# A change to a kernel

A Trainium2 kernel in Tile. Each change is traced through the code before it is run; then its result is given, and at the end why.

## The inputs

From the reference program:

~~~python
D_MODEL = 2048
BATCH = 1
SEQ = 512
DEPTH = 1
HEAD_DIM = 64
FOX_HEADS = 8
SWA_HEADS = 8
SWA_KV_HEADS = 2
MOBA_HEADS = 8
FOX_WIDTH = FOX_HEADS * HEAD_DIM
SWA_WIDTH = SWA_HEADS * HEAD_DIM
SWA_KV_WIDTH = SWA_KV_HEADS * HEAD_DIM
MOBA_WIDTH = MOBA_HEADS * HEAD_DIM
Q_BLOCK = 128
SWA_WINDOW = 128
MOBA_BLOCK = 256
MOBA_TOPK = 3
MOBA_Q_CHUNK = 64
DEEPNORM_ALPHA = (2.0 * DEPTH) ** 0.25
DEEPNORM_BETA = (8.0 * DEPTH) ** -0.25
LN_EPS = 1e-5
FORGET_BIAS_INIT = 2.0
NEG_INF = -1e30
IN_SEGMENTS = (
    ("fox_q", FOX_WIDTH), ("fox_k", FOX_WIDTH), ("fox_v", FOX_WIDTH), ("fox_z", FOX_WIDTH), ("fox_f", FOX_HEADS),
    ("swa_q", SWA_WIDTH), ("swa_k", SWA_KV_WIDTH), ("swa_v", SWA_KV_WIDTH), ("swa_z", SWA_WIDTH),
    ("moba_q", MOBA_WIDTH), ("moba_k", MOBA_WIDTH), ("moba_v", MOBA_WIDTH), ("moba_z", MOBA_WIDTH),
    ("gate_fox", D_MODEL), ("gate_swa", D_MODEL), ("gate_moba", D_MODEL),
)
N_IN = sum(size for _, size in IN_SEGMENTS)
def setup_inputs(seed: int = 0) -> dict:
    key = jax.random.key(seed)
    ks = jax.random.split(key, 11)
    f32 = jnp.float32
    x = jax.random.normal(ks[0], (BATCH, SEQ, D_MODEL), f32)
    col_scale = jnp.concatenate([jnp.full((size,), DEEPNORM_BETA if name.endswith("_v") else 1.0, f32)
                                 for name, size in IN_SEGMENTS])
    forget_offset = jnp.concatenate([jnp.full((size,), FORGET_BIAS_INIT if name == "fox_f" else 0.0, f32)
                                     for name, size in IN_SEGMENTS])
    w_in = jax.random.normal(ks[1], (DEPTH, D_MODEL, N_IN), f32) * (D_MODEL ** -0.5) * col_scale
    b_in = 0.02 * jax.random.normal(ks[2], (DEPTH, N_IN), f32) + forget_offset
    swa_sinks = 0.5 * jax.random.normal(ks[3], (DEPTH, SWA_HEADS), f32)
    w_branch_fox = jax.random.normal(ks[4], (DEPTH, FOX_WIDTH, D_MODEL), f32) * (FOX_WIDTH ** -0.5) * DEEPNORM_BETA
    w_branch_swa = jax.random.normal(ks[5], (DEPTH, SWA_WIDTH, D_MODEL), f32) * (SWA_WIDTH ** -0.5) * DEEPNORM_BETA
    w_branch_moba = jax.random.normal(ks[6], (DEPTH, MOBA_WIDTH, D_MODEL), f32) * (MOBA_WIDTH ** -0.5) * DEEPNORM_BETA
    w_out = jax.random.normal(ks[7], (DEPTH, D_MODEL, D_MODEL), f32) * (D_MODEL ** -0.5) * DEEPNORM_BETA
    ln_gain = 1.0 + 0.02 * jax.random.normal(ks[8], (DEPTH, D_MODEL), f32)
    ln_bias = 0.02 * jax.random.normal(ks[9], (DEPTH, D_MODEL), f32)
    return {"x": x, "w_in": w_in, "b_in": b_in, "swa_sinks": swa_sinks,
            "w_branch_fox": w_branch_fox, "w_branch_swa": w_branch_swa, "w_branch_moba": w_branch_moba,
            "w_out": w_out, "ln_gain": ln_gain, "ln_bias": ln_bias}
def setup_inputs(seed=0):
    import zlib
    import numpy as np
    out = dict(_drawn_inputs(seed))
    spreads = {}
    factors = {'b_in': 3.101,
     'swa_sinks': 8.0,
     'w_branch_swa': 3.345,
     'w_branch_moba': 2.983,
     'ln_gain': 8.207,
     'ln_bias': 7.974,
     'w_branch_fox': 5.018}
    for name, (base, spread) in spreads.items():
        noise = np.random.default_rng([zlib.crc32(name.encode()), seed]).standard_normal(out[name].shape)
        drawn = base * np.exp(spread * noise) if base else spread * noise
        out[name] = __import__('jax').numpy.asarray(drawn.astype(out[name].dtype))
    for name, factor in factors.items():
        out[name] = (out[name] * factor).astype(out[name].dtype)
    return out
~~~

## The kernel

This version passes the check below. Parts that the changes do not touch are left out, as marked.

~~~python
from contextlib import ExitStack
import concourse.bass as bass
import concourse.tile as tile
from concourse import mybir
from concourse._compat import with_exitstack
from concourse.masks import make_identity
F32 = mybir.dt.float32
F32R = mybir.dt.float32r
AF = mybir.ActivationFunctionType
ALU = mybir.AluOpType
P = 128
S = 512
D = 2048
KD = D // P
NH = 8
HD = 64
# ... lines 17 to 21 left out
SWA_Q, SWA_K, SWA_V, SWA_Z = 2056, 2568, 2696, 2824
MOBA_Q, MOBA_K, MOBA_V, MOBA_Z = 3336, 3848, 4360, 4872
GATES = (5384, 7432, 9480)
def tile_columns():
    cols = []
    for p in range(4):
# ... lines 28 to 39 stand in the diff
)
NV = 324
def weight_stream():
    ids = []
    t = 0
    def proj(n):
        nonlocal t
        for _ in range(n):
            ids.extend(("h", t, c) for c in range(4))
            t += 1
# ... lines 50 to 64 stand in the diff
def hybrid_kernel(ctx: ExitStack, tc: tile.TileContext, a: dict, out: bass.AP):
    nc = tc.nc
# ... lines 67 to 78 stand in the diff
        return psum.tile([P, S], F32, tag="acc", name=name, bufs=3)
    def att_tile(name):
        return psum.tile([P, S], F32, tag="att", name=name, bufs=5)
    def split(raw, hi, lo):
        nc.scalar.activation(hi, raw, AF.Copy)
        nc.vector.tensor_sub(lo, raw, hi.bitcast(F32))
    ids = weight_stream()
    raws, parts = {}, {}
    held = {}
    tasks = {}
    def at(i, order, f, *args):
        tasks.setdefault(i, []).append((order, len(tasks.get(i, ())), f, args))
    def load(j):
        if 2 * j < len(ids) and j not in raws:
            raws[j] = stage.tile([P, 1024], F32, tag="raw", name="raw", bufs=raw_bufs)
            nc.sync.dma_start(raws[j], a["ws"][j])
    def prepare(i):
        if i >= len(ids) or i in parts:
            return None
        load(i // 2)
        raw = raws[i // 2][:, (i % 2) * S:(i % 2 + 1) * S]
        if i in held:
            hi, lo = held[i]
        else:
            hi = stage.tile([P, S], F32R, tag="hi", name="hi")
            lo = stage.tile([P, S], F32R, tag="lo", name="lo")
        parts[i] = (hi, lo)
        nc.scalar.activation(hi, raw, AF.Copy)
        def lower():
            nc.vector.tensor_sub(lo, raw, hi.bitcast(F32))
# ... lines 109 to 125 stand in the diff
        if n == 0:
            nc.sync.dma_start(vraw[n][:, :NV], a["wv"][n][:, :NV])
            load_x(0)
            nc.sync.dma_start(vraw[n][:, NV:2 * NV], a["wv"][n][:, NV:])
        else:
            nc.sync.dma_start(vraw[n][:, :2 * NV], a["wv"][n])
    def prepare_v(n):
        hi = stage.tile([P, S], F32R, tag="hi", name="hi")
        lo = stage.tile([P, S], F32R, tag="lo", name="lo")
        split(vraw[n // 2][:, (n % 2) * NV:(n % 2 + 1) * NV], hi[:, :NV], lo[:, :NV])
        if n == 0:
            for c in (slice(0, 256), slice(256, S)):
                nc.vector.tensor_copy(xh[:, 0, c], xraw[0][:, c])
                nc.vector.tensor_sub(xl[:, 0, c], xraw[0][:, c], xh[:, 0, c].bitcast(F32))
        elif n < KD:
            split(xraw[n], xh[:, n], xl[:, n])
        vparts[n] = (hi, lo)
    load_v(0)
    for k in range(1, 4):
        load_x(k)
    load_v(1)
    load_v(2)
    warm = stage.tile([P, S], F32R, tag="hi", name="warm")
    nc.vector.memset(warm.bitcast(F32), 0.0)
# ... lines 150 to 157 stand in the diff
    nc.gpsimd.affine_select(tri, ones, pattern=[[1, S]], compare_op=ALU.is_ge, fill=0.0, base=0,
                            channel_multiplier=-1)
    causal = const.tile([P, P], F32, name="causal")
    nc.gpsimd.memset(causal, 0.0)
    nc.gpsimd.affine_select(causal, causal, pattern=[[-1, P]], compare_op=ALU.is_ge, fill=8 * NEG, base=0,
                            channel_multiplier=1)
    band = const.tile([P, 256], F32, name="band")
    nc.gpsimd.iota(band, pattern=[[1, 256]], base=-P, channel_multiplier=-1,
                   allow_small_or_imprecise_dtypes=True)
    nc.gpsimd.affine_select(band, band, pattern=[[-1, 256]], compare_op=ALU.is_ge, fill=NEG, base=P,
# ... lines 168 to 182 stand in the diff
                continue
            r = raw[:, c0:c0 + HD * nh].rearrange("p (h d) -> p h d", d=HD)
            nc.scalar.activation(dst[:, st, h0:h0 + nh, :HD], r, AF.Copy)
            nc.vector.tensor_sub(dst[:, st, h0:h0 + nh, HD:], r,
                                 dst[:, st, h0:h0 + nh, :HD].bitcast(F32))
    def forget_bias():
        nlf = const.tile([P, 32], F32, name="nlf")
        fl = flog.rearrange("p a b -> p (a b)")
        t0 = const.tile([P, 32], F32, name="t0")
# ... lines 192 to 208 left out
        n3 = nlf.rearrange("p (a b) -> p a b", b=NH)
        nc.scalar.activation(pair[:, :, :NH], n3, AF.Copy)
        nc.vector.tensor_sub(pair[:, :, 32:32 + NH], n3, pair[:, :, :NH].bitcast(F32))
        return pair
    def running_sum(pair):
        csum = att_tile("csum")
        for st in range(4):
            nc.tensor.matmul(csum[:, st * P:], pair[:, st], tri[:, :S - st * P], start=(st == 0), stop=(st == 3))
        rows = work.tile([P, S], F32, tag="tmp", name="rows")
# ... lines 218 to 252 stand in the diff
            qs = work.tile([P, S], F32R, tag="qs", name="qs", bufs=3)
            nc.scalar.activation(qs[halves[e]], acc[halves[e]], AF.Identity, bias=bT[halves[e], t:t + 1])
            res.append(qs)
    def q_lower(acc, t, res):
        for e, qs in enumerate(res):
            mine, other = halves[e], halves[1 - e]
            nc.vector.scalar_tensor_tensor(qs[other], acc[mine], bT[mine, t:t + 1], qs[mine].bitcast(F32),
                                           op0=ALU.add, op1=ALU.subtract)
    def k_upper(acc, t, res):
        for e in range(2):
            kh = work.tile([P, S], F32R, tag="kh", name="kh", bufs=3)
            for o in halves:
                nc.scalar.activation(kh[o], acc[halves[e]], AF.Identity, bias=bT[halves[e], t:t + 1])
            res.append((kh, work.tile([P, S], F32R, tag="kl", name="kl", bufs=3)))
    def k_lower(acc, t, res):
        for e, (kh, kl) in enumerate(res):
            mine = halves[e]
            for o in halves:
# ... lines 271 to 283 stand in the diff
            nc.sync.dma_start(row, a["scratch"][h:h + 1].to_broadcast([P, S]))
            return
        w = 256 if kind == "swa" else S
        env["table"] = work.tile([P, S], F32, tag="T", name="table")
        nc.gpsimd.tensor_scalar(env["table"][:, :w], band if kind == "swa" else dist_env["dist"],
                                2.0 ** (-(h + 1)), 8.0, op0=ALU.mult, op1=ALU.mult)
    def unit_scores(kind, h, i, env, u):
        if i == 0:
            env["pth"] = work.tile([P, 13, P], F32R, tag="pth", name="pth")
            env["ptl"] = work.tile([P, 13, P], F32R, tag="ptl", name="ptl")
# ... lines 294 to 296 left out
        qs, (kh, kl) = env["q"][env["e"]], env["k"][env["g"]]
# ... lines 298 to 306 left out
        st = work.tile([P, 4], F32, tag="st", name="st", bufs=4)
# ... lines 308 to 326 left out
        full, st = u["full"], u["st"]
# ... lines 328 to 331 left out
        lt, st = u["lt"], u["st"]
# ... lines 333 to 346 left out
    def head_values(kind, h, env):
        o = env["o"] = att_tile("o")
        for kb in range(4):
            q1 = min(kb + 2, 4) if kind == "swa" else 4
            cell = 2 * kb if kind == "swa" else 4 * kb
            for m, pp in enumerate((env["pth"], env["ptl"])):
                nc.tensor.matmul(o[:, kb * P:q1 * P], env["v"][:, kb, env["vh"]], pp[:, cell:cell + q1 - kb],
                                 start=(kb == 0 and m == 0), stop=(kb == 3 and m == 1), skip_group_check=True)
    def head_low(kind, h, env):
        mine = halves[env["e"]]
# ... lines 357 to 365 stand in the diff
        for e in range(2):
            h = 2 * p + e
            g = p // 2 if kind == "swa" else e
            env = {"q": q, "k": k, "z": z, "v": v, "vh": g if kind == "swa" else h, "e": e, "g": g}
            first = base + int(4 * e * spacing)
            at(first - (4 if kind == "fox" else 0), 0, table_for, kind, h, env)
            for i in range(4):
                s = base + int((4 * e + i) * spacing)
                u = {}
                a_ = (kind, h, i, env, u)
                at(s, 8, unit_scores, *a_)
                at(s + 1, 0, unit_max, *a_)
                at(s + 1, 5, unit_exp, *a_)
                at(s + 2, 1, unit_norm, *a_)
                at(s + 3, 8, unit_turn, *a_)
                at(s + 4, 1, unit_upper, *a_)
                at(s + 4, 6, unit_lower, *a_)
            at(s + 6, 8, head_values, kind, h, env)
            at(s + 7, 2, head_low, kind, h, env)
            at(s + 7, 7, head_out, kind, h, env)
        return s + 7
    where = {}
    for i, (kind, t, c) in enumerate(ids):
# ... lines 389 to 391 left out
        _, t, c = ids[i]
        if c == 0:
            accs[t] = acc_tile(f"h{t}")
        hi, lo = parts.pop(i)
# ... lines 396 to 404 left out
    def mv_step(i):
        _, hf, g = ids[i]
        if g == 0:
            mv_acc[hf] = [acc_tile(f"mv{hf}{j}") for j in range(2)]
        hi, lo = parts.pop(i)
        for j in range(2):
            k, cc = 2 * g + j, slice(j * 256, (j + 1) * 256)
            for st in range(4):
                o = mv_acc[hf][st // 2][:, (st % 2) * 256:(st % 2 + 1) * 256]
                lx = slice(st * P, (st + 1) * P)
                nc.tensor.matmul(o, xh[:, k, lx], hi[:, cc], start=(k == 0 and st % 2 == 0), stop=False,
                                 skip_group_check=True)
                nc.tensor.matmul(o, xl[:, k, lx], hi[:, cc], start=False, stop=False, skip_group_check=True)
                nc.tensor.matmul(o, xh[:, k, lx], lo[:, cc], start=False, stop=(k == KD - 1),
                                 skip_group_check=True)
        if g == 6:
            mv_acc["b", hf] = work.tile([P, S], F32, tag="T", name="vbm")[:, :256]
            nc.sync.dma_start(mv_acc["b", hf], a["bm"][hf:hf + 1].to_broadcast([P, 256]))
        if g == 7:
            for st in range(4):
                at(i + 1 + st // 2, 3, mv_evac, hf, st)
    vm = {}
    def mv_evac(hf, st):
        if hf == 0 and st == 0:
            vm["v"] = const.tile([P, 4, NH, P], F32R, tag="v", name="vmoba")
        raw = work.tile([P, S], F32, tag="tmp", name="mraw")
        nc.vector.tensor_add(raw[:, :256], mv_acc[hf][st // 2][:, (st % 2) * 256:(st % 2 + 1) * 256],
                             mv_acc["b", hf])
        r = raw[:, :256].rearrange("p (h d) -> p h d", d=HD)
        d = vm["v"][:, st, 4 * hf:4 * hf + 4]
        nc.scalar.activation(d[:, :, :HD], r, AF.Copy)
        nc.vector.tensor_sub(d[:, :, HD:], r, d[:, :, :HD].bitcast(F32))
    def evac(t, res, *steps):
        ends[t] = [(*x, res) for x in steps]
# ... lines 439 to 444 stand in the diff
        q, k, z = [], [], []
        evac(t, q, *Q)
        evac(t + 1, k, *K)
        evac(t + 2, z, *Z)
        plan_pair("fox", p, where["h", t + 1] + 3 + 4, 1.5, q, k, z, vfox)
        t += 3
# ... lines 451 to 462 stand in the diff
    dist_env = {}
    def make_dist():
        dist = work.tile([P, S], F32, tag="row", name="dist")
        nc.gpsimd.iota(dist, pattern=[[1, S]], base=-384, channel_multiplier=-1,
                       allow_small_or_imprecise_dtypes=True)
        nc.gpsimd.affine_select(dist, dist, pattern=[[-1, S]], compare_op=ALU.is_ge, fill=NEG, base=384,
                                channel_multiplier=1)
        dist_env["dist"] = dist
    at(where["h", t], 0, make_dist)
    for p in range(4):
# ... lines 473 to 482 stand in the diff
    def open_mix():
        att_ctx.close()
        mix = box["mix"] = mix_ctx.enter_context(tc.tile_pool(name="mix", bufs=1))
        box["ozh"] = mix.tile([P, 12, S], F32R, name="ozh")
# ... lines 487 to 532 stand in the diff
        last = box["last"] = ctx.enter_context(tc.tile_pool(name="last", bufs=1))
        for st in range(4):
            zr.append(last.tile([P, D], F32, name=f"z{st}"))
            nc.gpsimd.dma_start(zr[st], a["xn"][st])
            stats.append(last.tile([P, 5 if st == 3 else 4, 6], F32, name=f"stats{st}"))
        for n in ("ln_gain", "ln_bias"):
            box[n] = last.tile([P, D], F32, name=n)
            nc.gpsimd.dma_start(box[n], a[n].to_broadcast([P, D]))
        box["eps"] = last.tile([P, 1], F32, name="epst")
# ... lines 542 to 544 left out
    oacc = {}
    def out_mm(st, k, hi, lo, half=None):
        sl = slice(st * P, (st + 1) * P)
        o = oacc[st]
        if half is not None:
            cs = slice(half * 256, (half + 1) * 256)
            o, hi, lo = oacc[3 + half][:, :256], hi[:, cs], lo[:, cs]
        nc.tensor.matmul(o, yb["h"][:, k, sl], hi, start=(k == 0), stop=False)
        nc.tensor.matmul(o, yb["l"][:, k, sl], hi, start=False, stop=False)
        nc.tensor.matmul(o, yb["h"][:, k, sl], lo, start=False, stop=(k == KD - 1))
    def residual(ec, st, acc):
        z = zr[st][:, ec * S:(ec + 1) * S]
        nc.vector.scalar_tensor_tensor(z, z, ALPHA, acc, op0=ALU.mult, op1=ALU.add)
        nc.vector.bn_stats(stats[st][:, ec], z)
    def out_step(i):
        _, ec, k = ids[i]
        if k == 0:
            for st in range(4):
                oacc[st] = acc_tile(f"o{ec}{st}") if ec % 2 == 0 and st < 3 else att_tile(f"o{ec}{st}")
            if ec == 3:
                oacc[4] = acc_tile("o34")
        if ec == 3 and k >= 8:
            return
        hi, lo = parts.pop(i)
        for st in range(3 if ec == 3 else 4):
            out_mm(st, k, hi, lo)
        if ec == 3:
            out_mm(3, k, hi, lo, 0)
            out_mm(3, k, hi, lo, 1)
        if k == KD - 1:
            for st in range(4):
                at(i + 1, 1, residual, ec, st, oacc[st])
    def norm(st, middle=None):
        last = st == 3
        cut = 1536 if last else 1024
        mv = box["last"].tile([P, 5], F32, tag="mv", name="mv", bufs=2)
        nc.vector.bn_aggr(mv[:, 0:2], stats[st].rearrange("p a b -> p (a b)"))
        nc.scalar.activation(mv[:, 2:3], mv[:, 1:2], AF.Sqrt, bias=box["eps"])
        g, b, z, rows = box["ln_gain"], box["ln_bias"], zr[st], out[st * P:(st + 1) * P]
        def first(cs):
            nc.vector.scalar_tensor_tensor(z[:, cs], z[:, cs], mv[:, 0:1], g[:, cs], op0=ALU.subtract, op1=ALU.mult)
        def second(cs):
            nc.vector.scalar_tensor_tensor(z[:, cs], z[:, cs], mv[:, 3:4], b[:, cs], op0=ALU.mult, op1=ALU.add)
# ... lines 588 to 607 left out
                second(cs)
            nc.sync.dma_start(rows[:, :2 * S], z[:, :2 * S])
            for cs in left[2:]:
                second(cs)
        if last:
# ... lines 613 to 634 stand in the diff
        lower = prepare(i + 2)
        if lower:
            at(i, 2, lower)
        step[ids[i][0]](i)
        for _, _, f, args in sorted(tasks.pop(i, ()), key=lambda x: x[:2]):
            f(*args)
    first = where["o", 3] + 8
# ... lines 642 to 645 left out
    for st in range(3):
# ... lines 647 to 657 left out
def kernel(x, w_in, b_in, swa_sinks, w_branch_fox, w_branch_swa, w_branch_moba, w_out, ln_gain, ln_bias):
# ... lines 659 to 662 left out
    cols = tile_columns()
    arrays = {}
    def put(name, v):
        arrays[name] = np.ascontiguousarray(v)
    put("xT", x.T.reshape(KD, P, S))
    put("xn", x.reshape(4, P, D))
    wb = np.stack([np.asarray(v)[0] for v in (w_branch_fox, w_branch_swa, w_branch_moba)])
    wo = np.asarray(w_out)[0]
    def block(kind, t, c):
        if kind == "h":
            v = w[c * S:(c + 1) * S, cols[t]:cols[t] + P].reshape(4, P, P)
        elif kind == "v":
# ... lines 675 to 687 stand in the diff
    put("bv", np.stack([np.concatenate([b[c:c + m] for c, m in segs]) for segs in V_CHUNKS]))
    put("bm", b[MOBA_V:MOBA_V + 512].reshape(2, 256))
    put("sinks", np.asarray(swa_sinks))
    put("ln_gain", np.asarray(ln_gain))
    put("ln_bias", np.asarray(ln_bias))
# ... lines 693 to 698 stand in the diff
    r = run_bass_kernel_spmd(nc, [{f"in_{n}": v for n, v in arrays.items()}], core_ids=[0])
    return r.results[0]["out"].reshape(1, S, D)
~~~

## The check

Each version is built for the chip and then run in the instruction-level simulator with its race detector on. The run must end, and the outputs must be finite and agree with the reference within bounds. A version can fail by a data race, a semaphore race, a deadlock, NaN or inf, wrong values, a read of memory that it has not written, or a refusal by the build. The simulator fills memory that was never written with NaN and refuses most reads of bytes that still belong to an earlier tile. Tile gives a tile its slot at its first write; tiles of one tag take their slots in the order in which the code first writes them, while other ready work may be reordered; a deadlock over slots is found when the kernel is built.

## Change 1, to the kernel above

~~~diff
--- before.py
+++ after.py
@@ -28,12 +28,16 @@
         cols += [FOX_Q + P * p, FOX_K + P * p, FOX_Z + P * p]
     cols.append(SWA_K)
     for p in range(4):
-        cols += [SWA_Q + P * p, SWA_Z + P * p]
+        cols.append(SWA_Q + P * p)
     for p in range(4):
-        cols += [MOBA_Q + P * p, MOBA_K + P * p, MOBA_Z + P * p]
-    for dt in range(KD):
-        cols += [g + P * dt for g in GATES]
+        cols += [MOBA_Q + P * p, MOBA_K + P * p, SWA_Z + P * p]
+    for p in range(4):
+        cols.append(MOBA_Z + P * p)
     return cols
+PRODUCTS = ((1, "alpha", "a11", "a"), (6, "beta", "s2", "a"), (2, "alpha", "a12", "d"), (7, "beta", "s3", "b"),
+            (5, "gamma", "s1", "b"), (4, "beta", "a22", "d"), (3, "gamma", "s4", "c"))
+GROUPS = [(b, half) for half in range(2) for b in range(3)]
+QUADS = {"a": (0, 0), "b": (0, 1), "c": (1, 1), "d": (1, 0)}
 V_CHUNKS = (
     ((FOX_V, 320), (FOX_F, 4)),
     ((FOX_V + 320, 192), (SWA_V, 128), (FOX_F + 4, 4)),
@@ -50,15 +54,12 @@
     proj(12)
     proj(1)
     for p in range(4):
-        proj(2)
+        proj(1)
         if p % 2 == 1:
             ids.extend(("v", p // 2, g) for g in range(8))
-    proj(12)
-    proj(3)
-    for dt in range(KD):
-        if dt + 1 < KD:
-            proj(3)
-        ids.extend(("b", dt, b) for b in range(3))
+    proj(16)
+    for g in range(12):
+        ids.extend(("b", g, kt) for kt in range(4))
     ids.extend(("o", ec, k) for ec in range(4) for k in range(KD))
     return ids
 @with_exitstack
@@ -67,12 +68,17 @@
     ctx.enter_context(nc.allow_low_precision("float32 operands split exactly into float32r parts"))
     PS = bass.MemoryType.PSUM
     psum = ctx.enter_context(tc.tile_pool(name="psum", bufs=1, space=PS))
+    keep = ctx.enter_context(tc.tile_pool(name="keep", bufs=1))
+    bT = keep.tile([P, 64], F32, name="bT")
+    xh = keep.tile([P, KD, S], F32R, tag="bigh", name="xh")
+    xl = keep.tile([P, KD, S], F32R, tag="bigl", name="xl")
     stage = ctx.enter_context(tc.tile_pool(name="stage", bufs=3))
-    ozy = ctx.enter_context(tc.tile_pool(name="ozy", bufs=12))
-    keep = ctx.enter_context(tc.tile_pool(name="keep", bufs=1))
-    att_ctx = ExitStack()
-    const = att_ctx.enter_context(tc.tile_pool(name="const", bufs=1))
-    work = att_ctx.enter_context(tc.tile_pool(name="work", bufs=2))
+    ident = stage.tile([P, P], F32, name="ident", bufs=1)
+    gate_ctx = ExitStack()
+    sums = gate_ctx.enter_context(tc.tile_pool(name="sums", bufs=1))
+    post = gate_ctx.enter_context(tc.tile_pool(name="post", bufs=2))
+    x_ctx = ExitStack()
+    xin = x_ctx.enter_context(tc.tile_pool(name="xin", bufs=1))
     ctx.enter_context(tc.manual_schedule())
     raw_bufs = 4
     def acc_tile(name):
@@ -109,17 +115,11 @@
             for d in range(1, raw_bufs):
                 load(i // 2 + d)
         return lower
-    bT = keep.tile([P, 81], F32, name="bT")
-    xh = keep.tile([P, KD, S], F32R, tag="bigh", name="xh")
-    xl = keep.tile([P, KD, S], F32R, tag="bigl", name="xl")
-    sinkc = const.tile([P, NH], F32, name="sinkc")
-    nsink = const.tile([P, NH], F32, name="nsink")
-    vfox = const.tile([P, 4, NH, P], F32R, tag="v", name="vfox")
-    vswa = const.tile([P, 4, 2, P], F32R, name="vswa")
-    flog = const.tile([P, 4, NH], F32, name="flog")
+    sh = sums.tile([P, 8, 768], F32R, name="sh")
+    sl = sums.tile([P, 8, 768], F32R, name="sl")
     xraw, vraw, vparts = {}, {}, {}
     def load_x(k):
-        xraw[k] = ozy.tile([P, S], F32, tag="ozy", name="xraw")
+        xraw[k] = xin.tile([P, S], F32, tag="x", name="xraw", bufs=16)
         nc.sync.dma_start(xraw[k], a["xT"][k])
     def load_v(n):
         vraw[n] = stage.tile([P, 1024], F32, tag="raw", name="rawv", bufs=raw_bufs)
@@ -150,8 +150,241 @@
     wacc = att_tile("warm")
     for n in range(WARM):
         nc.tensor.matmul(wacc, warm[:, :P], warm, start=True, stop=True)
-    ident = const.tile([P, P], F32, name="ident")
     make_identity(nc, ident)
+    nc.gpsimd.dma_start(bT, a["bT"])
+    vb = [post.tile([P, S], F32, tag="bias", name=f"vb{j}")[:, :NV] for j in range(2)]
+    for j in range(2):
+        nc.gpsimd.dma_start(vb[j], a["bv"][j:j + 1].to_broadcast([P, NV]))
+    vacc = [[acc_tile(f"va{i}") for i in range(3)] + [att_tile("va3")], None]
+    def v_evac(ps, st):
+        raw = post.tile([P, S], F32, tag="c", name="vout")[:, :NV]
+        nc.vector.tensor_add(raw, vacc[ps][st][:, :NV], vb[ps])
+        nc.scalar.dma_start(a["vs"][ps, :, st], raw)
+    s1raw = []
+    lo2, hi2 = slice(0, 256), slice(256, 512)
+    def x_sums(g):
+        e, o = xraw[2 * g], xraw[2 * g + 1]
+        if g % 2 == 0:
+            s1raw.append(post.tile([P, S], F32, tag="pu"[g // 4], name="s1raw"))
+        s1 = s1raw[g // 2][:, (g % 2) * 256:(g % 2 + 1) * 256]
+        t = xin.tile([P, 768], F32, tag="t", name="xsum", bufs=2)
+        nc.gpsimd.tensor_tensor(out=s1, in0=e[:, hi2], in1=o[:, hi2], op=ALU.add)
+        nc.gpsimd.tensor_tensor(out=t[:, 0:256], in0=s1, in1=e[:, lo2], op=ALU.subtract)
+        nc.gpsimd.tensor_tensor(out=t[:, 256:512], in0=e[:, lo2], in1=e[:, hi2], op=ALU.subtract)
+        nc.gpsimd.tensor_tensor(out=t[:, 512:768], in0=o[:, lo2], in1=t[:, 0:256], op=ALU.subtract)
+        return t
+    def x_sums_split(g, t):
+        split(t, sh[:, g], sl[:, g])
+    def s1_split(g):
+        s1 = s1raw[g // 2][:, (g % 2) * 256:(g % 2 + 1) * 256]
+        split(s1, xh[:, 2 * g, hi2], xl[:, 2 * g, hi2])
+    def v_step(n):
+        ps, k = divmod(n, KD)
+        wh, wl = (v[:, :NV] for v in vparts.pop(n))
+        for st in range(4):
+            o = vacc[ps][st][:, :NV]
+            lx = slice(st * P, (st + 1) * P)
+            nc.tensor.matmul(o, xh[:, k, lx], wh, start=(k == 0), stop=False)
+            nc.tensor.matmul(o, xl[:, k, lx], wh, start=False, stop=False)
+            nc.tensor.matmul(o, xh[:, k, lx], wl, start=False, stop=(k == KD - 1))
+    for n in range(2):
+        prepare_v(n)
+    pend = {}
+    gate_loads = {}
+    for n in range(2 * KD):
+        if n + 4 < KD:
+            load_x(n + 4)
+        if n % 2 == 0 and n // 2 + 3 < KD:
+            load_v(n // 2 + 3)
+        if n + 2 < 2 * KD:
+            prepare_v(n + 2)
+        if n == KD:
+            vacc[1] = [att_tile(f"vc{i}") for i in range(4)]
+        if KD - 1 <= n < KD + 7:
+            pend[n] = x_sums(n - KD + 1)
+        v_step(n)
+        if KD <= n < KD + 8:
+            x_sums_split(n - KD, pend[n - 1])
+        if n >= KD + 2 and n % 2 == 0:
+            s1_split((n - KD - 2) // 2)
+        if KD + 1 <= n < KD + 5:
+            v_evac(0, n - KD - 1)
+    x_ctx.close()
+    rawp = gate_ctx.enter_context(tc.tile_pool(name="rawp", bufs=4))
+    raw_of = {}
+    def load_gate(sc, q, blk):
+        if sc >= len(GROUPS):
+            return
+        if q == "c":
+            r = stage.tile([P, 1024], F32, tag="raw", name="rawc", bufs=raw_bufs)
+        else:
+            r = rawp.tile([P, 1024], F32, tag=q, name="raw" + q)
+        raw_of[sc, q, blk] = r
+        nc.sync.dma_start(r, a["wa"][(sc * 4 + "abcd".index(q)) * 4 + blk])
+    def stationary(name, g):
+        if name == "a11":
+            return xh[:, 2 * g, lo2], xl[:, 2 * g, lo2]
+        if name == "a12":
+            return xh[:, 2 * g + 1, lo2], xl[:, 2 * g + 1, lo2]
+        if name == "a22":
+            return xh[:, 2 * g + 1, hi2], xl[:, 2 * g + 1, hi2]
+        if name == "s1":
+            return xh[:, 2 * g, hi2], xl[:, 2 * g, hi2]
+        c = slice(256 * "234".index(name[1]), 256 * "234".index(name[1]) + 256)
+        return sh[:, g, c], sl[:, g, c]
+    gparts = {}
+    def gate_prepare(n):
+        sc, m = divmod(n, 56)
+        prod, g = PRODUCTS[m // 8], m % 8
+        raw = raw_of[sc, prod[3], g // 2][:, (g % 2) * S:(g % 2 + 1) * S]
+        hi = stage.tile([P, S], F32R, tag="hi", name="ghi")
+        lo = stage.tile([P, S], F32R, tag="lo", name="glo")
+        split(raw, hi, lo)
+        gparts[n] = (hi, lo)
+    def combine(sc, out, x, y, blk, op):
+        o, p, q = (raw_of[sc, k, blk] for k in (out, x, y))
+        nc.vector.tensor_tensor(out=o, in0=p, in1=q, op=op)
+    COMBINE = {}
+    for blk in range(4):
+        COMBINE[2 * blk] = ("b", "c", "b", blk, ALU.subtract)
+        COMBINE[7 + 2 * blk] = ("a", "b", "a", blk, ALU.add)
+        COMBINE[26 + 2 * blk] = ("b", "c", "a", blk, ALU.subtract)
+        COMBINE[35 + 2 * blk] = ("d", "d", "a", blk, ALU.subtract)
+    LOADS = {}
+    for blk in range(4):
+        LOADS.setdefault(35 + 2 * blk, []).append(("b", blk))
+        LOADS.setdefault(36 + 2 * blk, []).append(("a", blk))
+        LOADS.setdefault(43 + 2 * blk, []).append(("d", blk))
+        LOADS.setdefault(50 + 2 * blk, []).append(("c", blk))
+    sums_of, evs = {}, {}
+    def bank(sc, name, u):
+        if (sc, name, u) not in sums_of:
+            first = (name, u) in (("alpha", 0), ("alpha", 1), ("beta", 0))
+            sums_of[sc, name, u] = (acc_tile if first else att_tile)(f"{name}{u}")
+        return sums_of[sc, name, u]
+    def gate_step(n):
+        sc, m = divmod(n, 56)
+        (p, name, st, _), g = PRODUCTS[m // 8], m % 8
+        (sth, stl), (hi, lo) = stationary(st, g), gparts.pop(n)
+        first, last = p in (1, 6, 5) and g == 0, p in (2, 4, 3) and g == 7
+        for u in range(2):
+            o, us = bank(sc, name, u), slice(u * P, (u + 1) * P)
+            nc.tensor.matmul(o, sth[:, us], hi, start=first, stop=False, skip_group_check=True)
+            nc.tensor.matmul(o, stl[:, us], hi, start=False, stop=False, skip_group_check=True)
+            nc.tensor.matmul(o, sth[:, us], lo, start=False, stop=last, skip_group_check=True)
+    def post_tile(sc, name, tag, u):
+        evs[sc, name, u] = post.tile([P, S], F32, tag=tag, name=name)
+        return evs[sc, name, u]
+    def finish(sc, t, i, n, u):
+        b, half = GROUPS[sc]
+        nc.gpsimd.tensor_tensor(out=t, in0=t, in1=evs[sc, "bias", n], op=ALU.add)
+        def rest():
+            nc.scalar.activation(t, t, AF.Sigmoid)
+            nc.scalar.dma_start(a["sigs"][(b * 4 + 2 * half + n) * 4 + 2 * i + u], t)
+        return rest
+    def gate_post(sc, m):
+        out = []
+        if m == 6:
+            for n in range(2):
+                evs[sc, "bias", n] = post.tile([P, S], F32, tag="bias", name="gbias")
+                nc.gpsimd.dma_start(evs[sc, "bias", n], a["bg"][2 * sc + n:2 * sc + n + 1].to_broadcast([P, S]))
+        elif m in (7, 8):
+            u = m - 7
+            nc.scalar.activation(post_tile(sc, "p1", "p", u), bank(sc, "alpha", u), AF.Copy)
+        elif m in (15, 16):
+            u = m - 15
+            nc.vector.tensor_add(post_tile(sc, "u2", "u", u), bank(sc, "beta", u), evs[sc, "p1", u])
+        elif m in (23, 24):
+            u = m - 23
+            nc.scalar.activation(post_tile(sc, "c11", "c", u), bank(sc, "alpha", u), AF.Copy)
+            out.append(finish(sc, evs[sc, "c11", u], 0, 0, u))
+        elif m in (31, 32):
+            u = m - 31
+            nc.vector.tensor_add(post_tile(sc, "u3", "c", u), bank(sc, "beta", u), evs[sc, "p1", u])
+        elif m in (39, 40):
+            u = m - 39
+            t = evs[sc, "u3", u]
+            nc.vector.tensor_add(t, bank(sc, "gamma", u), t)
+            out.append(finish(sc, t, 1, 1, u))
+        elif m in (47, 48):
+            u = m - 47
+            t = evs[sc, "p1", u]
+            nc.vector.tensor_add(t, bank(sc, "beta", u), t)
+            out.append(finish(sc, t, 1, 0, u))
+        elif m in (55, 56):
+            u = m - 55
+            t = evs[sc, "u2", u]
+            nc.vector.tensor_add(t, bank(sc, "gamma", u), t)
+            out.append(finish(sc, t, 0, 1, u))
+        return out
+    for q in "abcd":
+        for blk in range(4):
+            load_gate(0, q, blk)
+    items = 56 * len(GROUPS)
+    later = {}
+    xback = []
+    def x_back_load():
+        for r in range(2):
+            xback.append(rawp.tile([P, 1024], F32, tag="b", name="xback"))
+            nc.sync.dma_start(xback[r], a["xe"][r])
+    def x_back(r):
+        src = xback[r].rearrange("p (g c) -> p g c", c=256)
+        dst = [v.rearrange("p (g e) c -> p g e c", e=2)[:, 4 * r:4 * r + 4, 0, hi2] for v in (xh, xl)]
+        split(src, *dst)
+    def gate_ahead(n):
+        if n >= items:
+            if n - items < 2:
+                prepare(n - items)()
+            return
+        sc, m = divmod(n, 56)
+        if m in COMBINE:
+            combine(sc, *COMBINE[m])
+        gate_prepare(n)
+        for q, blk in LOADS.get(m, ()):
+            load_gate(sc + 1, q, blk)
+        for q, blk in LOADS.get(m + 56, ()):
+            load_gate(sc, q, blk)
+    gate_ahead(0)
+    gate_ahead(1)
+    for n in range(items):
+        sc, m = divmod(n, 56)
+        gate_ahead(n + 2)
+        gate_step(n)
+        if n < 4:
+            v_evac(1, n)
+        if n == 0:
+            s1_split(7)
+        for f in later.pop(n, ()):
+            f()
+        if m == 0 and sc:
+            later.setdefault(n + 3, []).extend(gate_post(sc - 1, 56))
+        later.setdefault(n + 3, []).extend(gate_post(sc, m))
+        if sc == len(GROUPS) - 1:
+            if m == 42:
+                x_back_load()
+            if m in (50, 52):
+                x_back((m - 50) // 2)
+    tail = gate_post(len(GROUPS) - 1, 56)
+    for n in sorted(later):
+        for f in later[n]:
+            f()
+    for f in tail:
+        f()
+    gate_ctx.close()
+    ozy = ctx.enter_context(tc.tile_pool(name="ozy", bufs=12))
+    att_ctx = ExitStack()
+    work = att_ctx.enter_context(tc.tile_pool(name="work", bufs=2))
+    const = att_ctx.enter_context(tc.tile_pool(name="const", bufs=1))
+    vfox = const.tile([P, 4, NH, P], F32R, tag="v", name="vfox")
+    vswa = const.tile([P, 4, 2, P], F32R, name="vswa")
+    flog = const.tile([P, 4, NH], F32, name="flog")
+    sinkc = const.tile([P, NH], F32, name="sinkc")
+    nsink = const.tile([P, NH], F32, name="nsink")
+    vld = [work.tile([P, 4, NV], F32, tag="pth", name=f"vld{j}") for j in range(2)]
+    for j in range(2):
+        nc.sync.dma_start(vld[j], a["vs"][j])
+    nc.gpsimd.dma_start(sinkc, a["sinks"].to_broadcast([P, NH]))
+    nc.vector.tensor_scalar(nsink, sinkc, -1.0, None, op0=ALU.mult)
     ones = work.tile([P, S], F32, tag="L", name="ones", bufs=3)
     nc.gpsimd.memset(ones, 8.0)
     tri = work.tile([P, S], F32R, tag="L", name="tri", bufs=3)
@@ -168,15 +401,8 @@
                             channel_multiplier=1)
     nc.gpsimd.affine_select(band, band, pattern=[[1, 256]], compare_op=ALU.is_ge, fill=NEG, base=-1,
                             channel_multiplier=-1)
-    nc.gpsimd.dma_start(bT, a["bT"])
-    nc.gpsimd.dma_start(sinkc, a["sinks"].to_broadcast([P, NH]))
-    vb = [work.tile([P, S], F32, tag="T", name=f"vb{j}")[:, :NV] for j in range(2)]
-    for j in range(2):
-        nc.gpsimd.dma_start(vb[j], a["bv"][j:j + 1].to_broadcast([P, NV]))
-    vacc = [[acc_tile(f"va{i}") for i in range(3)] + [att_tile("va3")], None]
-    def v_evac(ps, st, dests):
-        raw = work.tile([P, S], F32, tag="tmp", name="vraw")
-        nc.vector.tensor_add(raw[:, :NV], vacc[ps][st][:, :NV], vb[ps])
+    def v_split(ps, st, dests):
+        raw = vld[ps][:, st]
         for dst, h0, nh, c0 in dests:
             if dst is flog:
                 nc.gpsimd.tensor_copy(flog[:, st, h0:h0 + nh], raw[:, c0:c0 + nh])
@@ -218,35 +444,8 @@
         nc.scalar.activation(rows[:NH], csum[32:32 + NH], AF.Copy)
         nc.vector.tensor_add(rows[:NH], csum[:NH], rows[:NH])
         nc.sync.dma_start(a["scratch"], rows[:NH])
-    def v_step(n):
-        ps, k = divmod(n, KD)
-        wh, wl = (v[:, :NV] for v in vparts.pop(n))
-        for st in range(4):
-            o = vacc[ps][st][:, :NV]
-            lx = slice(st * P, (st + 1) * P)
-            nc.tensor.matmul(o, xh[:, k, lx], wh, start=(k == 0), stop=False)
-            nc.tensor.matmul(o, xl[:, k, lx], wh, start=False, stop=False)
-            nc.tensor.matmul(o, xh[:, k, lx], wl, start=False, stop=(k == KD - 1))
     fox_dests = ([(vfox, 0, 5, 0), (flog, 0, 4, 320)],
                  [(vfox, 5, 3, 0), (vswa, 0, 2, 192), (flog, 4, 4, 320)])
-    for n in range(2):
-        prepare_v(n)
-    for n in range(2 * KD):
-        if n + 4 < KD:
-            load_x(n + 4)
-        if n % 2 == 0 and n // 2 + 3 < KD:
-            load_v(n // 2 + 3)
-        if n + 2 < 2 * KD:
-            prepare_v(n + 2)
-        else:
-            prepare(n + 2 - 2 * KD)()
-        if n == KD:
-            vacc[1] = [att_tile(f"vc{i}") for i in range(4)]
-        v_step(n)
-        if n == 4:
-            nc.vector.tensor_scalar(nsink, sinkc, -1.0, None, op0=ALU.mult)
-        if KD + 1 <= n < KD + 5:
-            v_evac(0, n - KD - 1, fox_dests[0])
     halves = (slice(0, HD), slice(HD, P))
     def q_upper(acc, t, res):
         for e in range(2):
@@ -271,13 +470,21 @@
                 nc.vector.scalar_tensor_tensor(kl[o], acc[mine], bT[mine, t:t + 1], kh[mine].bitcast(F32),
                                                op0=ALU.add, op1=ALU.subtract)
     def z_gate(acc, t, res):
-        sg = keep.tile([P, S], F32, tag="sig", name="sg", bufs=3)
+        sg = ozy.tile([P, S], F32, tag="sig", name="sg", bufs=3)
         nc.scalar.activation(sg, acc, AF.Sigmoid, bias=bT[:, t:t + 1])
         res.append(sg)
     def z_silu(acc, t, res):
         ot = ozy.tile([P, S], F32, tag="ozy", name="ot")
         nc.vector.scalar_tensor_tensor(ot, acc, bT[:, t:t + 1], res[0], op0=ALU.add, op1=ALU.mult)
         res[0] = ot
+    def late_gate(acc, t, res):
+        sg = ozy.tile([P, S], F32, tag="sig", name="sg", bufs=3)
+        nc.scalar.activation(sg, acc, AF.Sigmoid, bias=bT[:, t:t + 1])
+        res.append(sg)
+    def late_silu(acc, t, res):
+        ot, sg = res
+        nc.vector.scalar_tensor_tensor(sg, acc, bT[:, t:t + 1], sg, op0=ALU.add, op1=ALU.mult)
+        nc.gpsimd.tensor_tensor(out=ot, in0=ot, in1=sg, op=ALU.mult)
     def table_for(kind, h, env):
         if kind == "fox":
             row = env["table"] = work.tile([P, S], F32, tag="row", name="row")
@@ -357,9 +564,15 @@
         env["t"] = work.tile([P, S], F32, tag="tmp", name="otmp")
         nc.scalar.activation(env["t"][mine], env["o"][HD:], AF.Copy)
     def head_out(kind, h, env):
-        mine, o, ot, t = halves[env["e"]], env["o"], env["z"][0], env["t"]
-        nc.vector.tensor_add(t[mine], o[:HD], t[mine])
-        nc.gpsimd.tensor_tensor(out=ot[mine], in0=t[mine], in1=ot[mine], op=ALU.mult)
+        mine, o, t = halves[env["e"]], env["o"], env["t"]
+        if kind == "fox":
+            ot = env["z"][0]
+            nc.vector.tensor_add(t[mine], o[:HD], t[mine])
+            nc.gpsimd.tensor_tensor(out=ot[mine], in0=t[mine], in1=ot[mine], op=ALU.mult)
+            return
+        if env["e"] == 0:
+            env["z"].append(ozy.tile([P, S], F32, tag="ozy", name="ot"))
+        nc.vector.tensor_add(env["z"][0][mine], o[:HD], t[mine])
     oz = []
     def plan_pair(kind, p, base, spacing, q, k, z, v):
         oz.append(z)
@@ -439,6 +652,7 @@
     Q = ((1, 2, q_upper), (2, 2, q_lower))
     K = ((1, 2, k_upper), (2, 2, k_lower))
     Z = ((1, 3, z_gate), (2, 3, z_silu))
+    ZL = ((1, 3, late_gate), (2, 3, late_silu))
     t = 0
     last_att = 0
     for p in range(4):
@@ -451,12 +665,14 @@
     kv = []
     evac(t, kv, *K)
     t += 1
+    swa0 = where["h", t] + 3 + 4
+    zs, zm = [], []
     for p in range(4):
         q, z = [], []
         evac(t, q, *Q)
-        evac(t + 1, z, *Z)
-        plan_pair("swa", p, where["h", t] + 3 + 4, 1.0 if p % 2 == 0 else 1.5, q, kv, z, vswa)
-        t += 2
+        plan_pair("swa", p, swa0 + 8 * p, 1.0, q, kv, z, vswa)
+        zs.append(z)
+        t += 1
     class Lazy:
         def __getitem__(self, ix):
             return vm["v"][ix]
@@ -473,10 +689,13 @@
         q, k, z = [], [], []
         evac(t, q, *Q)
         evac(t + 1, k, *K)
-        evac(t + 2, z, *Z)
-        last_att = plan_pair("moba", p, where["h", t + 1] + 3 + 4, 1.5 if p < 3 else 1.25, q, k, z, Lazy())
+        evac(t + 2, zs[p], *ZL)
+        last_att = plan_pair("moba", p, where["h", t + 1] + 3 + 4, 1.5 if p < 3 else 1.0, q, k, z, Lazy())
+        zm.append(z)
         t += 3
-    gate0 = t
+    for p in range(4):
+        evac(t + p, zm[p], *ZL)
+    t += 4
     mix_ctx = ExitStack()
     box = {}
     sigs, ys = {}, {}
@@ -487,46 +706,56 @@
         box["ozl"] = mix.tile([P, 12, S], F32R, name="ozl")
     def split_oz(j):
         split(oz[j][0], box["ozh"][:, j], box["ozl"][:, j])
-    def gate_evac(acc, t, res):
-        dt = (t - gate0) // 3
-        if dt % 2 == 0:
-            sg = keep.tile([P, S], F32, tag="sig", name="sig", bufs=3)
-        else:
-            sg = box["mix"].tile([P, S], F32, tag="sig", name="sig", bufs=3)
-        nc.scalar.activation(sg, acc, AF.Sigmoid, bias=bT[:, t:t + 1])
-        sigs[t - gate0] = sg
-    for g in range(48):
-        evac(gate0 + g, None, (1, 3, gate_evac))
+    def load_sig(g):
+        dblk, b = divmod(g, 3)
+        for st in range(4):
+            sigs[g, st] = box["mix"].tile([P, S], F32, tag="sig", name="sig", bufs=8)
+            nc.sync.dma_start(sigs[g, st], a["sigs"][(b * 4 + dblk) * 4 + st])
+    bracc = {}
     def branch_step(i):
-        _, dt, b = ids[i]
-        br = att_tile("br")
+        _, g, kt = ids[i]
+        b = g % 3
+        if kt == 0:
+            for st in range(4):
+                bracc[g, st] = acc_tile("br") if g % 2 == 0 and st < 3 else att_tile("br")
         hi, lo = parts.pop(i)
         oh, ol = box["ozh"], box["ozl"]
-        for kt in range(4):
-            cc = slice(kt * P, (kt + 1) * P)
-            mm = [(hi, oh), (hi, ol), (lo, oh)]
-            for n, (w, o) in enumerate(mm):
-                nc.tensor.matmul(br, w[:, cc], o[:, 4 * b + kt], start=(kt == 0 and n == 0),
+        for st in range(4):
+            ss = slice(st * P, (st + 1) * P)
+            for n, (w, o) in enumerate([(hi, oh), (hi, ol), (lo, oh)]):
+                nc.tensor.matmul(bracc[g, st], o[:, 4 * b + kt, ss], w, start=(kt == 0 and n == 0),
                                  stop=(kt == 3 and n == 2))
-        at(i + 1, 3, branch_evac, dt, b, br)
-    def branch_evac(dt, b, br):
+        if kt == 3:
+            for st in range(4):
+                at(i + 1 + st // 2, 3, branch_evac, g, st)
+            if b == 2:
+                for dt in range(4):
+                    at(i + 4 + dt // 2, 8, turn_y, g // 3, dt)
+                    at(i + 5 + dt // 2, 1, y_upper, g // 3, dt)
+                    at(i + 5 + dt // 2, 4, y_lower, g // 3, dt)
+    def branch_evac(g, st):
+        dblk, b = divmod(g, 3)
         if b == 0:
-            if dt < 12:
-                ys[dt] = ozy.tile([P, S], F32, tag="ozy", name="y")
-            else:
-                ys[dt] = box["mix"].tile([P, S], F32, tag="y", name="y", bufs=4)
-        y, sg = ys[dt], sigs[3 * dt + b]
+            ys[dblk, st] = box["mix"].tile([P, S], F32, tag="y", name="y", bufs=8)
+        y, sg, br = ys[dblk, st], sigs[g, st], bracc[g, st]
         if b == 0:
             nc.vector.tensor_mul(y, br, sg)
         else:
             nc.vector.tensor_mul(sg, br, sg)
             nc.vector.tensor_add(y, y, sg)
     yb = {}
-    def split_y(dt):
-        if dt == 0:
+    def turn_y(dblk, dt):
+        if not yb:
             yb["h"] = keep.tile([P, KD, S], F32R, tag="bigh", name="yh")
             yb["l"] = keep.tile([P, KD, S], F32R, tag="bigl", name="yl")
-        split(ys[dt], yb["h"][:, dt], yb["l"][:, dt])
+        yt = yb["t", dblk, dt] = att_tile("yt")
+        for st in range(4):
+            nc.tensor.transpose(yt[:, st * P:(st + 1) * P], ys[dblk, st][:, dt * P:(dt + 1) * P], ident)
+    def y_upper(dblk, dt):
+        nc.scalar.activation(yb["h"][:, 4 * dblk + dt], yb["t", dblk, dt], AF.Copy)
+    def y_lower(dblk, dt):
+        k = 4 * dblk + dt
+        nc.vector.tensor_sub(yb["l"][:, k], yb["t", dblk, dt], yb["h"][:, k].bitcast(F32))
     zr, stats = [], []
     def open_last():
         mix_ctx.close()
@@ -613,22 +842,22 @@
             nc.sync.dma_start(rows[:, 2 * S:cut], z[:, 2 * S:cut])
         nc.sync.dma_start(rows[:, cut:], z[:, cut:])
     for st in range(4):
-        at(st, 3, v_evac, 1, st, fox_dests[1])
+        for ps in range(2):
+            at(st, 3, v_split, ps, st, fox_dests[ps])
     nl = {}
     at(4, 4, lambda: nl.update(n=forget_bias()))
     at(6, 8, lambda: running_sum(nl["n"]))
     mix0 = last_att + 1
     at(mix0, 0, open_mix)
     for j in range(12):
-        at(mix0 + j // 3, 4, split_oz, j)
+        at(max(mix0 + j // 4, where["h", 29 + j - 8] + 6 if j >= 8 else 0), 4, split_oz, j)
     b0 = where["b", 0]
-    assert mix0 + 4 <= b0 + 2 and mix0 <= where["h", gate0 + 3] + 4, (mix0, b0)
+    assert mix0 + 2 <= b0, (mix0, b0)
+    at(mix0, 5, load_sig, 0)
+    for g in range(11):
+        at(where["b", g] + 1, 5, load_sig, g + 1)
     o0 = where["o", 0]
-    for j in range(12):
-        at(where["b", 14] + 1 + j // 2, 4, split_y, j)
-    for j in range(12, 16):
-        at(o0 + 1 + (j - 12), 4, split_y, j)
-    at(o0 + 5, 4, open_last)
+    at(o0 + 6, 9, open_last)
     step = {"h": proj_step, "v": mv_step, "b": branch_step, "o": out_step}
     for i in range(len(ids)):
         assert i in parts
@@ -675,13 +904,26 @@
             n = MOBA_V + 256 * t
             v = w[c * 256:(c + 1) * 256, n:n + 256].reshape(2, P, 256)
         elif kind == "b":
-            v = wb[c, :, t * P:(t + 1) * P].reshape(4, P, P)
+            v = wb[t % 3, c * P:(c + 1) * P, (t // 3) * S:(t // 3 + 1) * S].reshape(1, P, S)
         else:
             v = wo[c * P:(c + 1) * P, t * S:(t + 1) * S].reshape(1, P, S)
         return v.transpose(1, 0, 2).reshape(P, S)
     ids = weight_stream()
     put("ws", np.stack([np.concatenate([block(*i), block(*j)], axis=1) for i, j in zip(ids[::2], ids[1::2])]))
-    put("bT", np.stack([b[c:c + P] for c in cols], axis=1))
+    put("bT", np.concatenate([np.stack([b[c:c + P] for c in cols], axis=1), np.zeros((P, 64 - len(cols)), b.dtype)],
+                             axis=1))
+    wa, bg = [], []
+    for gate, half in GROUPS:
+        c0 = GATES[gate] + 1024 * half
+        wg = w[:, c0:c0 + 1024].reshape(4, 2, 2, P, 2, S)
+        for q in "abcd":
+            kh, n = QUADS[q]
+            wa.append(wg[:, :, kh, :, n].transpose(0, 2, 1, 3).reshape(4, P, 1024))
+        bg.append(b[c0:c0 + 1024].reshape(2, S))
+    put("wa", np.concatenate(wa))
+    put("bg", np.concatenate(bg))
+    xe = x.T.reshape(2, 4, 2, P, 2, 256)[:, :, 0, :, 1]
+    put("xe", xe.transpose(0, 2, 1, 3).reshape(2, P, 1024))
     wv = [np.concatenate([w[:, c:c + m] for c, m in segs], axis=1) for segs in V_CHUNKS]
     put("wv", np.concatenate([v.reshape(KD // 2, 2, P, NV).transpose(0, 2, 1, 3).reshape(KD // 2, P, 2 * NV)
                               for v in wv]))
@@ -693,6 +935,8 @@
     nc = bacc.Bacc("TRN2", target_bir_lowering=False, num_devices=1)
     aps = {n: nc.dram_tensor(f"in_{n}", v.shape, F32, kind="ExternalInput").ap() for n, v in arrays.items()}
     aps["scratch"] = nc.dram_tensor("forget_rows", (NH, S), F32, kind="Internal").ap()
+    aps["vs"] = nc.dram_tensor("v_rows", (2, P, 4, NV), F32, kind="Internal").ap()
+    aps["sigs"] = nc.dram_tensor("gate_tiles", (48, P, S), F32, kind="Internal").ap()
     out = nc.dram_tensor("out", (S, D), F32, kind="ExternalOutput").ap()
     with tile.TileContext(nc) as tc:
         hybrid_kernel(tc, aps, out)
~~~

### Trace

1. Diff, in order.
- `tile_columns`, `weight_stream`: 33 projection tiles, `proj(1)` per SWA pair, `proj(16)`, 12 branch groups of 4; new `PRODUCTS`, `GROUPS`, `QUADS`.
- Pools: `keep`, `stage` (+`ident`), `sums`, `post`, `xin`; `xraw` moves to `xin`; later `rawp`, then `ozy`, `work`, `const`.
- V phase moved ahead; `v_evac` stores to DRAM `vs`; `x_sums`, `s1_split`.
- Gate phase: tags `a`, `b`, `d`, `raw`; PSUM `alpha`, `beta`, `gamma`; DRAM `sigs`.
- `v_split` reads `vld`; `late_gate`, `late_silu`; `head_out` stores an ungated `ot`.
- SWA and MoBA plans; branch step in token-major layout; `turn_y`, `y_upper`, `y_lower`; host arrays `wa`, `bg`, `xe`, `bT`.

2. Is the seven-product algebra right? S1=A21+A22, S2=S1-A11, S3=A11-A21, S4=A12-S2 match `x_sums`. `COMBINE`: items 0..6 give b=B22-B12; 7..13 give a=b+B11=T2; 26..32 give b=B22-T2=T1; 35..41 give d=B21-T2=-T4. First uses: `a` block 0 at item 8, T1 at 32, `d` at 40, each after its combine. Last old uses: `a` block 0 at item 1, T3 block 0 at item 25, before 26. Outputs: alpha=P1+P2; beta+p1=P1+P6+P7-P4; u3+P5; u2+P5+P3. All four quadrants are correct.

3. PSUM reads in mid group. `alpha` is read at m=7,8 and resumes at 16; `beta` is read at 15,16 and 31,32 and resumes at 24 and 40; `gamma` is read at 39,40 and resumes at 48. Starts occur only for p in (1, 6, 5), one tile per bank. The Trainium skill's PSUM page allows a synchronised read of a partial sum.

4. `LOADS` holds key 56 for ("c",3). At `gate_ahead(0)`, `LOADS.get(m + 56)` loads c3 of group 0 a second time: a fifth `raw` tile with four slots. The first c3 has no reader before `raw_of` is overwritten, so its slot frees after its DMA, and slots come from a free pool. The duplicate holds the same bytes. Harmless on those terms.

5. Space in the gate phase: keep 256+65536, stage 16384+12288+512, sums 49152, post 16384, rawp 49152. The sum is 209664, against about 208 KiB. It fits. In attention, `ident` and `sig` only change pools and `bT` shrinks; `vld` needs 5184 bytes of a 6656-byte `pth` slot. The mix phase: 94976 + 30720 + 49152 + 32768 = 207616. It fits.

6. `xh` even tiles, upper tokens: `s1_split(0)` comes at n=18, after `v_step` read k=0 at n=16; g=7 comes at gate item 0, with k=14 read at n=30. `x_back` at m=50,52 follows the last S1 matmul at m=39, and `xe` selects even k tiles and upper tokens. Restored before projection 0.

7. Host layouts. `wg[:, :, kh, :, n]` is (4,2,P,S), transposed to block, P, pair. `sigs` is written at (b*4+2*half+n)*4+2*i+u and read at (b*4+dblk)*4+st: the same index. `bT` has 33+31=64 columns. The `b` block rows kt*128 match `o[:, 4*b+kt]`.

8. Branch PSUM. After g=2, `turn_y` dt=0,1 run at i+4 with four `att` tiles of g=3 live. yt0 takes the fifth slot; yt1 waits for `branch_evac` of g=3 at i+5. That evac is on VectorE and needs only PE work issued earlier, so the wait ends. `oacc[4]` of the passing code waits likewise on `residual`.

9. Task times. Positions: t=12 at 48, t=13 at 52, t=14 at 56, v at 60..67, t=15 at 68, t=16 at 72, v at 76..83, t=17 at 84, t=27 at 124, b0=148. `last_att` = 131+7+7 = 145, `mix0` = 146, and the assert 148<=148 holds. `late_silu` for t=32 runs at 149, `split_oz(11)` at 150, first use at 159. MoBA pair 3 finishes at 145, before 149. SWA pair 3 ends at 97, before its `late_silu` at 133. All ordered.

10. `qs` has `bufs=3`, two tiles per pair. Previously two projections per SWA pair put the next `q_upper` at 64. Now t=14 ends at 59, so pair 1's `q_upper` runs at step 60. `swa0` = 52+7 = 59, so pair 0 scores at 59..62 (head 0) and 63..66 (head 1). Who holds the slots at 60? Pair 0 holds two, and the last fox `qs` was read at 57, so one is free. Pair 1's first `qs` takes it; the second needs head 0's slot, last read by `unit_scores` i=3 at step 62.

11. Does that wait end, as in step 8? The blocked instruction is a ScalarE activation at step 60, order 2. Behind it at step 60, order 5, is `unit_exp` for i=0 (s+1=60). Its body is left out; an exponential belongs to ScalarE by the skill's engine rules. At step 62 both `unit_turn` i=0 and `unit_scores` i=3 have order 8, and the insertion counter puts the turn first. The turn transposes what `unit_norm` at 61 makes from the exponentials. So PE waits on the turn, the turn on exp, exp is behind `q_upper`, `q_upper` waits on the `qs` slot, and that slot waits on scores i=3 behind the turn. This is a cycle when each engine keeps code order.

12. Could reordering break it? Only if the scheduler lifts `unit_exp` over the blocked activation. The kernel enters `tc.manual_schedule()` and orders its tasks by hand, which points to code order, though that is not stated. The same shape returns with pair 3: `q_upper` at 76, pair 2 scoring from 75. Fox pairs avoid it: `q_upper` at 12p+16 follows head 0's last score at 12p+15.

13. Remaining: `ozy` has exactly 12 outputs for 12 slots; `ys` has 8 slots for two groups; `yb` takes its slots after the last projection; `open_last` at o0+6 follows the last `y_lower` at o0+5. GpSimd operands are all in SBUF.

14. Weighing: arithmetic, layouts, space and PSUM use hold. The SWA schedule was compressed to one projection per pair while `qs` kept three buffers, which closes a wait cycle at step 60 under in-order engines. The forecast is a deadlock over slots found at build; the doubt is whether ready ScalarE work may pass the blocked write.

Verdict before the run: it deadlocks (chance of passing: 40 in 100).

### Result

The version deadlocked.

~~~text
DeadlockException: Deadlock detected!
Tile raw_6837 (needed by I-6838, InstDMACopy from kernel.py::100) is waiting for a slot of tag 'raw' (without tag= or offset=, a tile's tag is its name) of pool 'stage' (bufs=4); all of that tag's slots are held by raw_6543, raw_6603, raw_6675, raw_6749.
Tile qs_6746 (needed by I-6747, InstActivation from kernel.py::453) is waiting for a slot of tag 'qs' (without tag= or offset=, a tile's tag is its name) of pool 'work' (bufs=3); all of that tag's slots are held by qs_6598, qs_6600, qs_6744.
If the tiles on a line above must be live at the same time, raise bufs= for their tag or give some of them another tag.
  line 941, in kernel: with tile.TileContext(nc) as tc:
~~~

## Trying a fix

Steps 10 and 11 found it: `qs_6746` is pair 1's second tile, against `bufs=3`; `raw_6837` queues behind. A fourth slot holds both pairs, paid for by one spare `sig` slot. Likewise at 148 three `acc` branch tiles outrun `late_silu` at 149; it must run at 148.

~~~diff
--- before.py
+++ after.py
@@ -450,5 +450,5 @@
     def q_upper(acc, t, res):
         for e in range(2):
-            qs = work.tile([P, S], F32R, tag="qs", name="qs", bufs=3)
+            qs = work.tile([P, S], F32R, tag="qs", name="qs", bufs=4)
             nc.scalar.activation(qs[halves[e]], acc[halves[e]], AF.Identity, bias=bT[halves[e], t:t + 1])
             res.append(qs)
@@ -471,5 +471,5 @@
                                                op0=ALU.add, op1=ALU.subtract)
     def z_gate(acc, t, res):
-        sg = ozy.tile([P, S], F32, tag="sig", name="sg", bufs=3)
+        sg = ozy.tile([P, S], F32, tag="sig", name="sg", bufs=2)
         nc.scalar.activation(sg, acc, AF.Sigmoid, bias=bT[:, t:t + 1])
         res.append(sg)
@@ -479,5 +479,5 @@
         res[0] = ot
     def late_gate(acc, t, res):
-        sg = ozy.tile([P, S], F32, tag="sig", name="sg", bufs=3)
+        sg = ozy.tile([P, S], F32, tag="sig", name="sg", bufs=2)
         nc.scalar.activation(sg, acc, AF.Sigmoid, bias=bT[:, t:t + 1])
         res.append(sg)
@@ -653,5 +653,5 @@
     K = ((1, 2, k_upper), (2, 2, k_lower))
     Z = ((1, 3, z_gate), (2, 3, z_silu))
-    ZL = ((1, 3, late_gate), (2, 3, late_silu))
+    ZL = ((1, 3, late_gate), (1, 4, late_silu))
     t = 0
     last_att = 0
~~~

Four `qs` slots cover the peaks at steps 60 and 76. Each `sig` tile dies before the next but one, so two suffice, and 2048 bytes move between tags with the total unchanged. At 148 the third branch tile waits for `late_silu`, now ahead of step 149's `lower`, which needs the blocked matmuls' `hi` slot. The left-out attention bodies could still hide a tight tag at spacing 1.0, and values are untested, but a pass is likelier. Chance of passing: 72 in 100.

The patched version passed the check.

The run confirms that the patched version builds and passes; it was not run on a chip. The patch cures the reported deadlock and gives up one `sig` slot. "it must run at 148" is too strong: a place before step 149's `lower` would also end that wait. No run tested the `late_silu` hunk alone, so its need is unproven. That `qs_6746` belongs to pair 1 is likely. The duplicate `c` load in `gate_ahead` could also be mended.

## Why change 1 failed

The deciding rule is that a first write waits for a free slot of its tag, and, where `tc.manual_schedule()` keeps code order, the slot's last reader must not depend on work queued behind that write. It comes from the code's order and the build's message. Before the change, `proj(2)` put the next pair's `q_upper` at step 64, after head 0's last score at 62, so three `qs` slots were enough.

On a chip. The build stops while the instructions are being ordered, so no program exists and nothing reaches a chip.

The trace in hindsight. Steps 10 to 12 decided it. The result supports step 12's reading that code order holds under `tc.manual_schedule()`, so `unit_exp` did not pass the blocked activation. Step 11 rested on left-out bodies: that `unit_exp` uses ScalarE and that the turn needs its result. That the message shows the first pair transition is likely, not proved. Step 9 looked at when values are ready, but did not count the `acc` slots at step 148; the try did, and no run showed that wait by itself. Step 14's claim that PSUM use holds has the same gap. Steps 4 and 8, the duplicate `c` load and the `yt` wait, were closed by reasoning. The patched version keeps both and passes.

To carry over. When work between two producers of one tag is removed or moved, recompute at which step the next first write comes and which step last reads the slot it needs. Then check whether that reader depends on work queued behind the blocked write on the same engine.
